# A change to a kernel

A Trainium2 kernel in raw Bass. Each change is traced through the code before it is run; then its result is given, and at the end why.

## The inputs

From the reference program:

~~~python
D_MODEL = 1024
BATCH = 1
SEQ = 2048
DEPTH = 2
EPS = 1e-6
GLA_HEADS = 4
GLA_DK = 64
GLA_DV = 128
GLA_GATE_RANK = 16
GLA_TAU = 16.0
GLA_CHUNK = 64
GLA_WIDTH = GLA_HEADS * GLA_DV
MLA_HEADS = 4
MLA_Q_RANK = 256
MLA_KV_RANK = 128
MLA_NOPE = 128
MLA_ROPE = 64
MLA_V = 128
MLA_QBLOCK = 128
MLA_WIDTH = MLA_HEADS * MLA_V
ROPE_THETA = 10000.0
SG_GROUPS = 8
SG_WIDTH = 2 * D_MODEL
SG_CHUNK = 128
N_EVEN = (DEPTH + 1) // 2
N_ODD = DEPTH // 2
EVEN_SPLITS = (GLA_HEADS * GLA_DK, GLA_HEADS * GLA_DK, GLA_WIDTH, GLA_GATE_RANK, GLA_GATE_RANK, GLA_WIDTH,
               MLA_Q_RANK, MLA_KV_RANK, MLA_ROPE, MLA_WIDTH)
EVEN_IN = sum(EVEN_SPLITS)
ODD_IN = 3 * SG_WIDTH
kernel_name = "hybrid_gla_mla_gmlp_encoder"
_drawn_inputs = setup_inputs
def setup_inputs(seed: int = 0) -> dict:
    key = jax.random.key(seed)
    ks = jax.random.split(key, 32)
    nrm = lambda k, shape, s: jax.random.normal(k, shape, jnp.float32) * s
    gain = lambda k, shape: 1.0 + nrm(k, shape, 0.02)
    D = D_MODEL
    x = nrm(ks[0], (BATCH, SEQ, D), 1.0)
    c = nrm(ks[1], (BATCH, D), 1.0)
    positions = jnp.arange(SEQ, dtype=jnp.int32)[None, :] + jax.random.randint(ks[2], (BATCH, 1), 0, 1024, jnp.int32)
    return {
        "x": x,
        "c": c,
        "positions": positions,
        "w_mod": nrm(ks[3], (DEPTH, D, 3 * D), 0.5 * D ** -0.5),
        "b_mod": nrm(ks[4], (DEPTH, 3 * D), 0.1),
        "g_pre": gain(ks[5], (DEPTH, D)),
        "g_post": gain(ks[6], (DEPTH, D)),
        "w_in_e": nrm(ks[7], (N_EVEN, D, EVEN_IN), D ** -0.5),
        "gla_w_gate_f": nrm(ks[8], (N_EVEN, GLA_GATE_RANK, GLA_HEADS * GLA_DK), GLA_GATE_RANK ** -0.5),
        "gla_b_gate_f": nrm(ks[9], (N_EVEN, GLA_HEADS * GLA_DK), 0.5),
        "gla_w_gate_b": nrm(ks[10], (N_EVEN, GLA_GATE_RANK, GLA_HEADS * GLA_DK), GLA_GATE_RANK ** -0.5),
        "gla_b_gate_b": nrm(ks[11], (N_EVEN, GLA_HEADS * GLA_DK), 0.5),
        "gla_g_norm": gain(ks[12], (N_EVEN, GLA_DV)),
        "mla_g_q": gain(ks[13], (N_EVEN, MLA_Q_RANK)),
        "mla_w_uq": nrm(ks[14], (N_EVEN, MLA_Q_RANK, MLA_HEADS * (MLA_NOPE + MLA_ROPE)), MLA_Q_RANK ** -0.5),
        "mla_g_kv": gain(ks[15], (N_EVEN, MLA_KV_RANK)),
        "mla_w_ukv": nrm(ks[16], (N_EVEN, MLA_KV_RANK, MLA_HEADS * (MLA_NOPE + MLA_V)), MLA_KV_RANK ** -0.5),
        "w_out_e": nrm(ks[17], (N_EVEN, GLA_WIDTH + MLA_WIDTH, D), (GLA_WIDTH + MLA_WIDTH) ** -0.5),
        "w_in_o": nrm(ks[18], (N_ODD, D, ODD_IN), D ** -0.5),
        "sg_g_norm": gain(ks[19], (N_ODD, SG_WIDTH)),
        "sg_b_norm": nrm(ks[20], (N_ODD, SG_WIDTH), 0.02),
        "sg_w_s": nrm(ks[21], (N_ODD, SG_GROUPS, SG_CHUNK, SG_CHUNK), SG_CHUNK ** -0.5),
        "sg_b_s": 1.0 + nrm(ks[22], (N_ODD, SG_GROUPS, SG_CHUNK), 0.1),
        "w_out_o": nrm(ks[23], (N_ODD, SG_WIDTH, D), SG_WIDTH ** -0.5),
    }
def setup_inputs(seed=0):
    import zlib
    import numpy as np
    out = dict(_drawn_inputs(seed))
    spreads = {}
    factors = {'g_pre': 3.381,
     'g_post': 6.079,
     'gla_g_norm': 8.0,
     'mla_g_q': 8.0,
     'mla_g_kv': 8.0,
     'sg_g_norm': 8.0,
     'sg_b_norm': 8.0,
     'sg_b_s': 2.708}
    for name, (base, spread) in spreads.items():
        noise = np.random.default_rng([zlib.crc32(name.encode()), seed]).standard_normal(out[name].shape)
        drawn = base * np.exp(spread * noise) if base else spread * noise
        out[name] = __import__('jax').numpy.asarray(drawn.astype(out[name].dtype))
    for name, factor in factors.items():
        out[name] = (out[name] * factor).astype(out[name].dtype)
    return out
~~~

## The kernel

This version passes the check below. Parts that the changes do not touch are left out, as marked.

~~~python
from contextlib import ExitStack
import numpy as np
import concourse.bass as bass
from concourse import mybir
F32 = mybir.dt.float32
F32R = mybir.dt.float32r
I32 = mybir.dt.int32
ALU = mybir.AluOpType
ACT = mybir.ActivationFunctionType
AX = mybir.AxisListType.X
ds = bass.ds
P = 128
D = 1024
S = 2048
KD = D // P
NT = S // P
# ... lines 17 to 20 left out
MH, NOPE, ROPE, MV = 4, 128, 64, 128
QR, KVR = 256, 128
SGW = 2048
# ... lines 24 to 32 left out
O_RKR = 2 * RANK
# ... lines 34 to 39 left out
def emit(nc, a, out):
# ... lines 41 to 46 left out
    x1 = scratch("x1", (S, D))
    gla_vs = scratch("gla_vs", (NT, P, GH * DV + 2 * DV))
    gla_a = scratch("gla_a", (NT, P, GH, P))
    sg_v = scratch("sg_v", (S, SGW))
    sgT = scratch("sgT", (CT, P, S))
    with ExitStack() as ctx:
        def sem(name):
            return ctx.enter_context(nc.semaphore(name))
        def at(name, off, shape, dt=F32):
            return nc.alloc_sbuf_tensor_at(name, shape, dt, offset=off)
        K = 1024
        base = (nc.sbuf_base + 63) // 64 * 64
        ident = at("ident", base, [P, P])
        ones = at("ones", base + 512, [P, P])
        mod_a = at("mod_a", base + 1024, [P, 2, KD])
        mod_b = at("mod_b", base + 1088, [P, 2, KD])
        cvec = at("cvec", base + 1152, [P, KD])
        gpre = at("gpre", base + 1184, [P, 2, KD])
        small = at("small", base + 1248, [P, 80])
        gate = at("gate", base + 1568, [P, 2, D])
        negh = at("negh", base + 1568 + 8 * K, [P, 16])
        zero = at("zero", base + 1632 + 8 * K, [P, 8])
        eps = small[:, 52:53]
        H0 = base + 1664 + 8 * K
        hTh = at("hTh", H0, [P, KD, S], F32R)
        hTl = at("hTl", H0 + 64 * K, [P, KD, S], F32R)
        X0 = H0 + 128 * K
        macc0 = at("macc0", X0, [P, 2 * D])
        mw0 = at("mw0", X0 + 8 * K, [P, 4, D])
        whi0 = at("whi0", X0, [P, 2, KD, P], F32R)
        wlo0 = at("wlo0", X0 + 8 * K, [P, 2, KD, P], F32R)
        wraw0 = at("wraw0", X0 + 16 * K, [P, 2, D])
        xt = at("xt", X0 + 24 * K, [P, 2, 4, D])
# ... lines 80 to 85 stand in the diff
        W0, W1 = (wraw0, whi0, wlo0), (wraw1, whi1, wlo1)
        PS = ctx.enter_context(nc.psum_tensor("PS", [P, 8, 512], F32))
# ... lines 88 to 90 left out
        def const_load(sp):
            sp.dma_start(cvec[:, :], a["cvec"]).then_inc(s_const, 16)
            sp.dma_start(ident[:, :], a["cst"][:, C_ID:C_ID + P]).then_inc(s_const, 16)
# ... lines 94 to 107 left out
        s_mod = sem("s_mod")
        def mod_rows(sp):
            for l in range(2):
                sp.dma_start(gate[:, l, :], a["gpost"][l:l + 1, :].broadcast_to([P, D])).then_inc(s_gp, 16)
            sp.wait_ge(s_mz, 1)
            sp.dma_start(macc0[0:1, :], a["bmod"][0:1, 0:2 * D]).then_inc(s_gp, 16)
        def mod_load(sp, n):
# ... lines 115 to 117 left out
            sp.dma_start(mw0[:, n % 4, :], a["wmod"][0, k * P:(k + 1) * P, half * D:(half + 1) * D]).then_inc(s_mw[n % 4], 16)
# ... lines 119 to 137 left out
        def mod_end(dve, l):
            dve.wait_ge(s_mps, l + 1)
            dve.scalar_tensor_tensor(mod_a[:, l, :], PS[:, 0, KD:2 * KD], 1.0, gpre[:, l, :], ALU.add, ALU.mult
                                     ).then_inc(s_mod, 1)
            dve.tensor_copy(mod_b[:, l, :], PS[:, 0, 0:KD]).then_inc(s_mod, 1)
        s_x = [sem("s_x0"), sem("s_x1")]
        s_sq = sem("s_sq")
        s_rs = sem("s_rs")
        s_xn = sem("s_xn")
# ... lines 147 to 162 stand in the diff
        def norm_act_front(act, g):
            act.wait_ge(s_x[g % 2], 16 * (g // 2 + 1))
            for t in range(4):
                n = 4 * g + t
# ... lines 167 to 178 stand in the diff
                act.wait_ge(s_mod, 2 * l + 2)
            if k % 2 == 0:
# ... lines 181 to 193 stand in the diff
            pool.wait_ge(s_sq, 4 * (g + 1))
            pool.tensor_scalar(small[:, r], small[:, c], 1.0 / D, EPS, ALU.mult, ALU.add).then_inc(s_rs, 1)
            pool.wait_ge(s_rs, 2 * g + 1)
            pool.tensor_tensor(small[:, r], small[:, r], negh[:, 0:4], ALU.pow).then_inc(s_rs, 1)
        def norm_pool_scale(pool, g):
            pool.wait_ge(s_rs, 2 * g + 2)
            if g:
                pool.wait_ge(s_tp, 8 * g)
# ... lines 202 to 207 stand in the diff
                k = (m + 1) % 8
                dve.wait_ge(s_tp, m + 2)
                if m % 32 == 0:
# ... lines 211 to 223 stand in the diff
            if k == 0:
# ... lines 225 to 235 stand in the diff
        s_wlo = sem("s_wlo")
        s_pb = sem("s_pb")
        s_pev = sem("s_pev")
        s_pst = [sem("s_pst0"), sem("s_pst1")]
        def tile_load(sp, name, g, i, s, w):
            sp.wait_ge(s_wlo, g + 1)
            sp.dma_start(w[0][:, s, :], a[name][ds(2 * i + s, 1), :, :].rearrange("a p f -> p (a f)")
                         ).then_inc(s_wr[s], 16)
        def tile_split(pool, g, h, s, w):
# ... lines 245 to 247 left out
            pool.wait_ge(s_pb, 16 if isinstance(g, int) and g == 2 else 4 * g + 4)
            pool.tensor_tensor(hi, w[0][:, s, :], zero[:, 0:1].broadcast_to([P, D]), ALU.add).then_inc(s_whi, 1)
            pool.wait_ge(s_whi, g + 1)
            pool.tensor_tensor(lo, w[0][:, s, :], hi.bitcast(F32), ALU.subtract).then_inc(s_wlo, 1)
        def tile_block(pe, s, tb, bank, w):
            b = slice(tb * 512, (tb + 1) * 512)
# ... lines 254 to 270 left out
        def proj_evict(act, j):
# ... lines 272 to 275 left out
            act.activation(pev[:, j % 2, :], PS[:, j % 2, :], ACT.Silu if g >= T_GZ else ACT.Copy).then_inc(s_pev, 1)
        def proj_block(pe, j):
# ... lines 278 to 280 left out
            if j < 8:
                pe.wait_ge(s_hl, 8 * (tb + 1))
# ... lines 283 to 368 left out
        def gates_load(sp):
            sp.wait_ge(s_tp, 32)
            sp.wait_ge(s_hl, 32)
            for dst, src in ((gw2[:, :], a["w2"]), (gb2[:, :], a["b2"]), (ggn[:, :], a["gnorm"]),
                             (gmask[:, :], a["cst"][:, C_MASK:C_INVF])):
                sp.dma_start(dst, src).then_inc(s_gc, 16)
# ... lines 375 to 391 left out
        def gates_act(act, i):
# ... lines 393 to 395 left out
            for u in range(2):
                act.wait_ge(s_gl, 2 * i + u + 1)
                act.activation(gt1[:, u, :], PS[:, 2 + 2 * (i % 2) + u, :], ACT.Abs, bias=gb2[:, n:n + 1]).then_inc(s_ga, 1)
# ... lines 399 to 401 left out
            act.activation(gt1[:, :, :], gt1[:, :, :], ACT.Ln, bias=1.0).then_inc(s_ga, 2)
        def gates_dve_start(dve):
            dve.wait_ge(s_tp, 32)
            dve.wait_ge(s_hl, 32)
# ... lines 406 to 410 left out
        def gates_dve(dve, i):
# ... lines 412 to 420 left out
            dve.tensor_tensor(gt2[:, :, :], gt2[:, :, :], gt1[:, :, :], ALU.subtract).then_inc(s_gmin, 2)
# ... lines 422 to 463 left out
        def level_fe(sp, t, p):
            s, tok = t % 2 * 2 + p, slice(t * P, (t + 1) * P)
# ... lines 466 to 472 left out
            sp.dma_start(l_fe[:, o + 2 * P:o + 3 * P], cumT[p, :, tok]).then_inc(s_ll[s], 16)
        def level_kq(sp, t, p):
            s, tok = t % 2 * 2 + p, slice(t * P, (t + 1) * P)
# ... lines 476 to 515 left out
        def level_pe(pe, y):
# ... lines 517 to 521 left out
            pe.sem_inc(s_mlb, 1)
# ... lines 523 to 868 left out
        def rope_keys(sp):
            for dst, r in ((kr32, 0), (krs, 1)):
                for half in range(4):
                    src = O_RKR + ROPE // 2 * ((half + r) % 2)
# ... lines 873 to 1041 left out
        def lat_pe(pe, t, part):
# ... lines 1043 to 1045 left out
            for n in LAT_USES[ph][part]:
# ... lines 1047 to 1057 left out
                if n == 0:
                    pe.wait_ge(s_psq, 2 * tb + 2)
                    for u in range(4):
                        tok = slice(u * P, (u + 1) * P)
# ... lines 1062 to 1086 left out
        def main_sp(sp):
            def load(t):
                s, tok = t % 4, slice(t * P, (t + 1) * P)
                if t >= 4:
                    sp.wait_ge(s_mo, t - 3)
                    sp.wait_ge(s_mc, t - 3)
                sp.dma_start(m_fe[:, s].rearrange("p d h c -> p (d h) c"), cumT[0:4, :, tok].rearrange("n p c -> p n c")
                             ).then_inc(s_ml[s], 16)
                sp.dma_start(m_kq[:, s].rearrange("p h w c -> p (h w) c"), projT[T_GK:T_GK + 4, :, tok].rearrange("n p c -> p n c")
                             ).then_inc(s_ml[s], 16)
                sp.dma_start(m_vs[:, s, :], gla_vs[t, :, :]).then_inc(s_ml[s], 16)
                sp.wait_ge(s_las[0], 16 * (t + 1))
                sp.wait_ge(s_las[1], 16 * (t + 1))
                sp.dma_start(attT[:, s, :, :], gla_a[t, :, :, :]).then_inc(s_ml[s], 16)
# ... lines 1101 to 1105 left out
            def store(t):
                sp.wait_ge(s_mgz, t + 1)
                sp.dma_start(mixT[0:GH, :, t * P:(t + 1) * P].rearrange("h p c -> p h c"), og[:, t % 2, :, :]
                             ).then_inc(s_mst[t % 2], 16)
# ... lines 1110 to 1336 left out
        def piece_pe(pe, h, n, bank):
# ... lines 1338 to 1343 left out
            else:
                for t in range(4):
                    tok, o = slice((4 * n - 16 + t) * P, (4 * n - 15 + t) * P), PS[:, bank, t * P:(t + 1) * P]
# ... lines 1347 to 1393 left out
        def mod1_load(sp, h, i, u):
            l, c = (0, 2 * D + u * 512) if h == MH - 1 else (1, (2 * h + u) * 512)
            sp.wait_ge(s_macc, i * 2 + (h * NT + u + 2 * KD - 1))
            sp.dma_start(mw1[:, u, :], a["wmod"][l:l + 1, ds(i * P, P), c:c + 512].rearrange("a p f -> (a p) f")).then_inc(s_mw[u], 16)
        def mod1_sum(dve, h, i, u):
# ... lines 1399 to 1403 left out
            dve.scalar_tensor_tensor(acc, mw1[:, u, :], cvec[:, ds(i, 1)], acc, ALU.mult, ALU.add).then_inc(s_macc, 1)
# ... lines 1405 to 1411 left out
        def mod1_end(dve):
            mod_end(dve, 1)
            for bank, m, j in ((1, 1, 0), (2, 1, 1), (3, 0, 0), (4, 0, 1)):
                g = gate[:, m, j * 512:(j + 1) * 512]
                dve.tensor_tensor(g, PS[:, bank, :], g, ALU.mult).then_inc(s_mod, 1)
        def attn_pe(pe):
# ... lines 1418 to 1443 left out
            def values(h, I, c):
# ... lines 1445 to 1448 left out
                for k in range(4 * c, 4 * c + 4):
                    o, tok = PS[:, 6, 0:2 * P], slice(k * P, (k + 1) * P)
# ... lines 1451 to 1454 left out
            def step(h, i, fill):
                I = i + h * NP_
                first = isinstance(i, int) and i == 0
                for u in range(2):
                    N = i * 2 + (h * NT + u)
                    turned = not (h == 0 and first and u == 0)
                    before = not (h == 0 and first)
# ... lines 1462 to 1513 left out
        def attn_act(act):
            def exps(N, i, u, b):
# ... lines 1516 to 1518 left out
                act.activation(pb_[:, u, blk(b)], PS[:, b, :], ACT.Exp, bias=nm[:, u:u + 1],
                               scale=rq2[:, 0, ds(i * 2 + u, 1)], accum_out=rs4[:, u, b:b + 1]).then_inc(s_exp, 1)
            def his(N, J, u, c):
                act.wait_ge(s_T, N * 4 + c + 9)
                act.wait_ge(s_O, J * 4 + (c + 1 if u == 0 else 4))
                act.activation(pth[:, 4 * c:4 * c + 4, u * P:(u + 1) * P], PS[:, 4 + c % 2, :].rearrange("p (k q) -> p k q", k=4),
                               ACT.Copy).then_inc(s_hi, 1)
            def step(h, i, fill):
                I = i + h * NP_
                for u in range(2):
                    N = i * 2 + (h * NT + u)
# ... lines 1530 to 1566 left out
        def attn_dve(dve):
# ... lines 1568 to 1582 left out
            def los(N, u, c):
                dve.wait_ge(s_hi, N * 4 + c + 1)
                o = slice(4 * c, 4 * c + 4), slice(u * P, (u + 1) * P)
                dve.tensor_tensor(ptl[:, o[0], o[1]], PS[:, 4 + c % 2, :].rearrange("p (k q) -> p k q", k=4),
                                  pth[:, o[0], o[1]].bitcast(F32), ALU.subtract).then_inc(s_lo, 1)
# ... lines 1588 to 1596 left out
            def step(h, i, fill):
                I = i + h * NP_
                for u in range(2):
                    N = i * 2 + (h * NT + u)
# ... lines 1601 to 1640 left out
        def attn_pool(pool):
            def split(N, I, u):
                pool.wait_ge(s_qi[u], I * 16 + 16)
                pool.wait_ge(s_S, N * 4 + 4)
                pool.tensor_tensor(qsl[:, u, 0:3:2, :], qraw[:, u, :, :],
                                   zero[:, 0:1].unsqueeze(1).broadcast_to([P, 2, P]), ALU.add).then_inc(s_q, 1)
                pool.wait_ge(s_q, N * 3 + 7)
                pool.tensor_tensor(qsl[:, u, 1, :], qraw[:, u, 0, :], qsl[:, u, 0, :].bitcast(F32), ALU.subtract).then_inc(s_q, 1)
                pool.wait_ge(s_q, N * 3 + 8)
                pool.tensor_tensor(qsl[ROPE:P, u, 2, :], qraw[ROPE:P, u, 1, :], qsl[ROPE:P, u, 2, :].bitcast(F32), ALU.subtract
                                   ).then_inc(s_q, 1)
                pool.wait_ge(s_q, N * 3 + 9)
            def diagonal(N, I, u):
                pool.wait_ge(s_rinv, N * 2 + 2)
                pool.wait_ge(s_rb, I + 1)
                pool.tensor_tensor(diag[:, u, :], ident[:, :], rinv[:, u:u + 1].broadcast_to([P, P]), ALU.mult).then_inc(s_dg, 1)
# ... lines 1657 to 1665 left out
        def attn_sp(sp):
# ... lines 1667 to 1669 left out
            def query(N, u):
                sp.wait_ge(s_q, N * 3 + 3)
                sp.dma_start(qraw[:, u, :, :], q_all[:, :, ds(N * P, P)].rearrange("w p q -> p w q")).then_inc(s_qi[u], 16)
# ... lines 1673 to 1676 left out
            def store(h, i, I):
                sp.wait_ge(s_oe, I + 2)
                sp.dma_start(mixT[h + GH, :, ds(i * (2 * P), 2 * P)], ost[:, :]
                             ).then_inc(s_ast, 16)
            def step(h, i, last):
                I = i + h * NP_
# ... lines 1683 to 1694 left out
            for h in range(MH):
                step(h, 0, False)
                with sp.Fori(1, NP_ - (h == MH - 1)) as i:
                    step(h, i, False)
            step(MH - 1, NP_ - 1, True)
            def last_store():
                store(MH - 1, NP_ - 1, MH * NP_ - 1)
                sp.wait_ge(s_ast, 16 * MH * NP_ + 16)
            return last_store
# ... lines 1704 to 1706 left out
        OX = (H0 + 64 * K, X0)
        OL = (24, 32)
        O_W = [dict(h=at("ow_h%d" % l, H0, [P, OK[l], D], F32R), lo=at("ow_l%d" % l, H0 + OK[l] * 4 * K, [P, OK[l], D], F32R),
                    f=at("of_%d" % l, OX[l], [P, OF[l], OK[l], P]), fh=at("of_h%d" % l, OX[l] + 8 * K, [P, 2, OK[l], P], F32R),
                    fl=at("of_l%d" % l, OX[l] + OL[l] * K, [P, 2, OK[l], P], F32R),
# ... lines 1712 to 1718 stand in the diff
        ossq = small[:, 50:52]
        s_owr = [sem("s_owr0"), sem("s_owr1")]
# ... lines 1721 to 1730 left out
        s_oz = sem("s_oz")
        s_ost = [sem("s_ost0"), sem("s_ost1")]
# ... lines 1733 to 1735 left out
            return (OK[0] + NT - O_G) * l + OK[l] + t - O_G
        def tile_loop(eng, step, last=NT):
# ... lines 1738 to 1744 stand in the diff
            for k in range(2):
                sp.dma_start(o["wr"][:, k, :], w[k]).then_inc(s_owr[k], 16)
            if l == 0:
                sp.wait_ge(s_macc, 2 * KD + MH * NT)
            for k in range(OK[l]):
                c = o_c(l, k)
                if k == 2 and before:
                    before()
# ... lines 1753 to 1759 left out
            def load_f(t, u):
                sp.wait_ge(s_ofl, o_f(l, t) + 1 - OF[l])
                sp.dma_start(o["f"][:, u % OF[l], :, :], feat[:, :, ds(t * P, P)].rearrange("k p c -> p k c")
                             ).then_inc(s_of[u], 16)
            def load_x(t, u):
                sp.wait_ge(s_oz, (NT * l + t) * 2 + 2)
                sp.dma_start(o["x"][:, u, :], res[ds(t * P, P), :]).then_inc(s_ox[u], 16)
            def store(t, u):
                sp.wait_ge(s_oz, (NT * l + t) * 2 + 6)
                sp.dma_start(out[ds(t * P, P), :], o["y"][:, u, :]).then_inc(s_ost[u], 16)
            def step(t, i, u):
                if not isinstance(t, int) or t < NT - 1:
                    load_f(t + 1, 1 - u)
                store(t - 2, u)
                load_x(t, u)
# ... lines 1775 to 1780 stand in the diff
                load_x(t + 2, t % 2)
                if t == 1:
                    load_f(6, 0)
# ... lines 1784 to 1794 stand in the diff
                act.wait_ge(s_owr[c % 2], 32 * (c // 2 + 1))
                act.activation(o["h"][:, k, :], o["wr"][:, c % 2, :], ACT.Copy).then_inc(s_owh, 1)
                if k >= 2:
                    act.wait_ge(s_ok, c - 1)
                act.activation(o["gh"][:, c % 2, :], o["gr"][:, c % 2, :], ACT.Copy).then_inc(s_ofh, 1)
            def split(t, i, u):
                act.wait_ge(s_of[u], (6 * l + i - 1) * 16)
                if isinstance(t, int) and t < O_G + 2:
                    if t == O_G + 1:
                        act.wait_ge(s_ok, o_c(l, OK[l]))
                else:
                    act.wait_ge(s_om, NT * l + t - 1)
                act.activation(o["fh"][:, u, :, :], o["f"][:, u % OF[l], :, :], ACT.Copy).then_inc(s_ofh, 1)
            def squares(t, i, u, bank=None):
                act.wait_ge(s_om, NT * l + t + 1)
                if l or not isinstance(t, int) or t >= 2:
                    act.wait_ge(s_ost[u], (i + NT // 2 * l) * 16)
                b = 4 * u if bank is None else bank
                act.activation(o["y"][:, u, :], PS[:, b:b + 2, :].rearrange("p b f -> p (b f)"), ACT.Square,
                               scale=D ** -0.5, accum_out=ossq[:, u:u + 1]).then_inc(s_osq, 1)
            def step(t, i, u):
                split(t, i, u)
                squares(t - 2, i - 1, u)
            split(4, 2, 0)
            squares(0, 0, 0, 0)
            squares(1, 0, 1, 2)
# ... lines 1821 to 1826 stand in the diff
            squares(NT - 2, NT // 2 - 1, 0)
            squares(NT - 1, NT // 2 - 1, 1)
        def out_pool(pool, l, between=None):
            o = O_W[l]
            for k in range(OK[l]):
                c = o_c(l, k)
                pool.wait_ge(s_ofh, o_f(l, O_G) - OK[l] + k + 1)
                pool.tensor_tensor(o["gl"][:, c % 2, :], o["gr"][:, c % 2, :], o["gh"][:, c % 2, :].bitcast(F32),
                                   ALU.subtract).then_inc(s_ofl, 1)
            def split(t, i, u):
                pool.wait_ge(s_ofh, o_f(l, t) + 1)
                pool.tensor_tensor(o["fl"][:, u, :, :], o["f"][:, u % OF[l], :, :], o["fh"][:, u, :, :].bitcast(F32),
                                   ALU.subtract).then_inc(s_ofl, 1)
            def rstd(t, i, u):
                n = NT * l + t
                pool.wait_ge(s_osq, n + 1)
                pool.tensor_tensor(ors[:, u:u + 1], ossq[:, u:u + 1], eps, ALU.add).then_inc(s_or, 1)
                pool.wait_ge(s_or, n * 2 + 1)
                pool.tensor_tensor(ors[:, u:u + 1], ors[:, u:u + 1], negh[:, 0:1], ALU.pow).then_inc(s_or, 1)
            def step(t, i, u):
                split(t, i, u)
                rstd(t - 2, i - 1, u)
            split(4, 2, 0)
            rstd(0, 0, 0)
            rstd(1, 0, 1)
            split(5, 2, 1)
            rstd(2, 1, 0)
            rstd(3, 1, 1)
            tile_loop(pool, step)
            if between:
# ... lines 1857 to 1863 stand in the diff
                dve.wait_ge(s_owh, c + 1)
                dve.tensor_tensor(o["lo"][:, k, :], o["wr"][:, c % 2, :], o["h"][:, k, :].bitcast(F32), ALU.subtract
                                  ).then_inc(s_owl, 1)
            def tile(t, i, u, bank=None):
                n, b = NT * l + t, 4 * u if bank is None else bank
                dve.wait_ge(s_or, n * 2 + 2)
                dve.scalar_tensor_tensor(o["y"][:, u, :], PS[:, b:b + 2, :].rearrange("p b f -> p (b f)"),
                                         ors[:, u:u + 1], gate[:, l, :], ALU.mult, ALU.mult).then_inc(s_oz, 1)
                dve.wait_ge(s_oz, n * 2 + 5)
                dve.wait_ge(s_ox[u], (i + NT // 2 * l) * 16 + 16)
# ... lines 1874 to 1879 stand in the diff
            if between:
                between()
            tile(NT - 2, NT // 2 - 1, 0)
            tile(NT - 1, NT // 2 - 1, 1)
        def out_pe(pe, l):
            w = O_W[l]
            if l == 0:
                pe.wait_ge(s_mod, 8)
            for k in range(OK[l]):
# ... lines 1889 to 1891 left out
                for t in range(O_G):
                    tok = slice(t * P, (t + 1) * P)
                    for half in range(2):
                        o, f = PS[:, 2 * t + half, :], slice(half * 512, half * 512 + 512)
                        pe.matmul(o, w["gh"][:, c % 2, tok], w["h"][:, k, f], start=(k == 0), stop=False)
                        pe.matmul(o, w["gh"][:, c % 2, tok], w["lo"][:, k, f], start=False, stop=False)
# ... lines 1898 to 1903 left out
            pe.sem_inc(s_ok, 1)
            def tile(t, u):
                n = NT * l + t
                pe.wait_ge(s_ofl, o_f(l, t) + 1)
                if isinstance(t, int):
                    pe.wait_ge(s_oz, (NT * l + 2 * u) * 2 + 6)
                else:
                    pe.wait_ge(s_oz, n * 2 + 2)
                for k in range(OK[l]):
                    for half in range(2):
                        o, c = PS[:, 4 * u + half, :], slice(half * 512, half * 512 + 512)
                        pe.matmul(o, w["fh"][:, u, k, :], w["h"][:, k, c], start=(k == 0), stop=False)
                        pe.matmul(o, w["fh"][:, u, k, :], w["lo"][:, k, c], start=False, stop=False)
                        mm = pe.matmul(o, w["fl"][:, u, k, :], w["h"][:, k, c], start=False, stop=(k == OK[l] - 1))
                mm.then_inc(s_om, 1)
            for u in range(2):
                tile(O_G + u, u)
            with pe.Fori(O_G // 2 + 1, NT // 2) as i:
                for u in range(2):
                    tile(i * 2 + u, u)
        NV = SGW // 512
        vsr = at("vsr", X0, [P, KD, 512])
        vsh = at("vsh", X0 + 16 * K, [P, KD, 512], F32R)
# ... lines 1927 to 1935 stand in the diff
        s_vk = sem("s_vk")
        s_vp = sem("s_vp")
        s_vev = sem("s_vev")
# ... lines 1939 to 1989 stand in the diff
            dve.wait_ge(s_vbn, NV * NT + 4)
            for t in range(NT):
                dve.bn_aggr(vmv[:, t, :], vst[:, t, :, :].rearrange("p n s -> p (n s)")).then_inc(s_vs, 1)
            dve.wait_ge(s_vs, NT + 2)
            dve.scalar_tensor_tensor(vnm[:, :], vmv[:, :, 0], -1.0, vrs[:, :], ALU.mult, ALU.mult).then_inc(s_vs, 1)
        def v_pool(pool):
            pool.wait_ge(s_vs, NT)
            pool.tensor_scalar(vrs[:, :], vmv[:, :, 1], EPS, None, ALU.add).then_inc(s_vs, 1)
# ... lines 1998 to 2022 stand in the diff
        vm = at("vm", X0 + 4 * K, [P, NT, P])
        sw = at("sw", X0 + 12 * K, [P, SG_G * P])
# ... lines 2025 to 2041 left out
        def uz_sp(sp):
            for j in range(4):
                sp.wait_ge(s_vst[j], E_vst + 16 * NV * NT // 4 + 1)
            sp.wait_ge(s_vp, NV * NT)
            for dst, src in ((sw[:, :], a["sgw"]), (sbs[:, :], a["sgbs"].broadcast_to([P, SG_G * P])),
                             (sgg[:, :], a["sgg"]), (sgb[:, :], a["sgb"])):
                sp.dma_start(dst, src).then_inc(s_uc, 16)
            for s in range(2):
                tile_load(sp, "wuz", N_TILES + s, 0, s, W1)
            def load_v(c):
                sp.wait_ge(s_um, E_um + c * 4)
                sp.dma_start(vm[:, :, :], sg_v[:, ds(c * P, P)].rearrange("(t p) c -> p t c", p=P)).then_inc(s_uv, 16)
            def store(c):
                sp.wait_ge(s_umz, E_umz + c * 4 + 6)
                sp.dma_start(sgT[ds(c, 1), :, :].rearrange("a p f -> p (a f)"), mT[:, :]).then_inc(s_ust, 16)
# ... lines 2057 to 2115 left out
        def uz_pe(pe):
# ... lines 2117 to 2121 left out
            pe.wait_ge(s_vev, NV * NT + 2)
            with pe.Fori(0, CT // 2) as grp:
                for half in range(2):
# ... lines 2125 to 2129 left out
                    for t in range(NT):
# ... lines 2131 to 2133 left out
                        mm = pe.matmul(PS[:, 4 + t // 4, t % 4 * P:t % 4 * P + P], vm[:, t, :], sw[:, ds(grp * P, P)],
# ... lines 2135 to 2143 left out
        def _(sp):
            start_sp(sp)
            proj_sp(sp)
# ... lines 2147 to 2156 stand in the diff
            out_sp(sp, 1, out, before=last_store)
            for u in range(2):
                sp.wait_ge(s_ost[u], 16 * NT)
        @block.gpsimd
        def _(pool):
            const_pool(pool)
            pool.sem_inc(s_wlo, 2)
            pool.wait_ge(s_set, 4)
            start_pool(pool)
            proj_pool(pool)
            main_pool(pool)
# ... lines 2168 to 2178 stand in the diff
        @block.scalar
        def _(act):
            const_act(act)
            start_act(act)
            proj_act(act)
# ... lines 2184 to 2196 stand in the diff
            out_act(act, 1)
        @block.vector
        def _(dve):
# ... lines 2200 to 2202 left out
            dve.sem_inc(s_lo, 2)
            dve.sem_inc(s_oe, 1)
            dve.sem_inc(s_rz, 1)
# ... lines 2206 to 2215 stand in the diff
            uz_dve(dve)
            out_dve(dve, 1)
        @block.tensor
        def _(pe):
            pe.sem_inc(s_pb, 8)
# ... lines 2221 to 2223 left out
            pe.sem_inc(s_S, 8)
            pe.sem_inc(s_T, 8)
# ... lines 2226 to 2235 stand in the diff
def lay_out(x, c, positions, w_mod, b_mod, g_pre, g_post, w_in_e, gla_w_gate_f, gla_b_gate_f,
            gla_w_gate_b, gla_b_gate_b, gla_g_norm, mla_g_q, mla_w_uq, mla_g_kv, mla_w_ukv, w_out_e,
# ... lines 2238 to 2240 left out
    def tile(w, cols):
        return w[:, cols].reshape(-1, P, len(cols)).transpose(1, 0, 2).reshape(P, -1)
    we = np.concatenate([w_in_e[0], np.zeros((D, 1), f)], axis=1)
# ... lines 2244 to 2272 left out
        "wv": c_(np.stack([tile(w_in_o[0], SGW + 512 * n + r(512)) for n in range(4)])),
# ... lines 2274 to 2290 left out
~~~

## The check

Each version is built for the chip and then run in the instruction-level simulator with its race detector on. The run must end, and the outputs must be finite and agree with the reference within bounds. A version can fail by a data race, a semaphore race, a deadlock, NaN or inf, wrong values, a read of memory that it has not written, or a refusal by the build. The simulator fills memory that was never written with NaN and refuses most reads of bytes that still belong to an earlier tile.

## Change 1, to the kernel above

~~~diff
--- before.py
+++ after.py
@@ -80,6 +80,10 @@
         pev = at("pev", X0 + 56 * K, [P, 2, 512])
         nt32 = at("nt32", X0 + 60 * K, [P, 4, 512])
         ndiag = at("ndiag", X0 + 68 * K, [P, 4, P])
+        xt4 = at("xt4", H0 + 112 * K, [P, 4, D])
+        xt5 = at("xt5", X0, [P, 4, D])
+        nt1 = at("nt1", X0 + 58 * K, [P, 4, 512])
+        junk1 = at("junk1", X0 + 66 * K, [P, D])
         wraw1 = at("wraw1", X0 + 24 * K, [P, 2, D])
         whi1 = at("whi1", X0 + 32 * K, [P, 2, KD, P], F32R)
         wlo1 = at("wlo1", X0 + 40 * K, [P, 2, KD, P], F32R)
@@ -147,16 +151,21 @@
         s_tp = sem("s_tp")
         s_hh = sem("s_hh")
         s_hl = sem("s_hl")
+        def x_tile(g, t):
+            return xt[:, g % 2, t, :] if g < 4 else (xt4 if g == 4 else xt5)[:, t, :]
         def norm_load(sp, l, groups):
             src = a["x"] if l == 0 else x1
             for g in groups:
                 q = g % 4
-                if g >= 2:
+                if l == 0 and g >= 2:
                     sp.wait_ge(s_tp, 8 * (g - 1))
+                if g >= 6:
+                    sp.wait_ge(s_tp, 8 * g)
                 if l:
                     for u in range(2):
                         sp.wait_ge(s_ost[u], 32 * (q + 1))
-                sp.dma_start(xt[:, g % 2, :, :], src[q * 512:(q + 1) * 512, :].rearrange("(t p) d -> p t d", p=P)
+                dst = xt[:, g % 2, :, :] if l == 0 else (xt4 if g == 4 else xt5)[:, :, :]
+                sp.dma_start(dst, src[q * 512:(q + 1) * 512, :].rearrange("(t p) d -> p t d", p=P)
                              ).then_inc(s_x[g % 2], 16)
         s_h32 = [sem("s_h32a"), sem("s_h32d")]
         junk = hTl[:, 6:8, 3 * 512:4 * 512]
@@ -167,12 +176,15 @@
                 if n:
                     act.wait_ge(s_sq, n)
                 c = 32 + 4 * (g % 2) + t
-                act.activation(junk, xt[:, g % 2, t, :].rearrange("p (a b) -> p a b", a=2), ACT.Square,
+                act.activation(junk if g < 4 else junk1[:, :].rearrange("p (a b) -> p a b", a=2),
+                               x_tile(g, t).rearrange("p (a b) -> p a b", a=2), ACT.Square,
                                accum_out=small[:, c:c + 1]).then_inc(s_sq, 1)
         def h_block(m):
             return (m % 8, slice((m // 8 % 4) * 512, (m // 8 % 4 + 1) * 512))
         def h_bank(m):
-            return 2 + m % 32 % 6
+            return (2, 3, 6, 7, 4, 5)[m % 32 % 6]
+        def nt(l):
+            return nt1 if l else nt32
         def norm_act(act, m):
             l, (k, b) = m // 32, h_block(m)
             if m % 32 == 0:
@@ -181,13 +193,13 @@
                 act.wait_ge(s_tp, m + 1)
                 if m >= 4:
                     act.wait_ge(s_hl, m - 3)
-                act.activation(nt32[:, m % 4, :], PS[:, h_bank(m), :], ACT.Identity, bias=mod_b[:, l, k:k + 1],
+                act.activation(nt(l)[:, m % 4, :], PS[:, h_bank(m), :], ACT.Identity, bias=mod_b[:, l, k:k + 1],
                                scale=mod_a[:, l, k:k + 1]).then_inc(s_h32[0], 1)
                 act.activation(hTh[:, k, b], PS[:, h_bank(m), :], ACT.Identity, bias=mod_b[:, l, k:k + 1],
                                scale=mod_a[:, l, k:k + 1]).then_inc(s_hh, 1)
             else:
                 act.wait_ge(s_h32[1], m // 2 + 1)
-                act.activation(hTh[:, k, b], nt32[:, m % 4, :], ACT.Copy).then_inc(s_hh, 1)
+                act.activation(hTh[:, k, b], nt(l)[:, m % 4, :], ACT.Copy).then_inc(s_hh, 1)
         def norm_pool_front(pool, g):
             c = slice(32 + 4 * (g % 2), 36 + 4 * (g % 2))
             r = slice(40 + 4 * (g % 2), 44 + 4 * (g % 2))
@@ -202,6 +214,11 @@
             for t in range(4):
                 r = 40 + 4 * (g % 2) + t
                 pool.tensor_tensor(ndiag[:, t, :], ident[:, :], small[:, r:r + 1].broadcast_to([P, P]), ALU.mult).then_inc(s_xn, 1)
+        def norm_dve_scale(dve, g):
+            dve.wait_ge(s_rs, 2 * g + 2)
+            for t in range(4):
+                r = 40 + 4 * (g % 2) + t
+                dve.tensor_scalar(x_tile(g, t), x_tile(g, t), small[:, r:r + 1], None, ALU.mult).then_inc(s_xn, 1)
         def norm_dve(dve, g):
             l = g // 4
             for m in range(8 * g, 8 * g + 8, 2):
@@ -211,13 +228,13 @@
                     dve.wait_ge(s_mod, 2 * l + 2)
                 if m >= 4:
                     dve.wait_ge(s_hl, m - 2)
-                dve.tensor_scalar(nt32[:, (m + 1) % 4, :], PS[:, h_bank(m + 1), :], mod_a[:, l, k:k + 1], mod_b[:, l, k:k + 1],
+                dve.tensor_scalar(nt(l)[:, (m + 1) % 4, :], PS[:, h_bank(m + 1), :], mod_a[:, l, k:k + 1], mod_b[:, l, k:k + 1],
                                   ALU.mult, ALU.add).then_inc(s_h32[1], 1)
                 for n in (m, m + 1):
                     k, b = h_block(n)
                     dve.wait_ge(s_h32[n % 2], n // 2 + 1)
                     dve.wait_ge(s_hh, n + 1)
-                    dve.tensor_tensor(hTl[:, k, b], nt32[:, n % 4, :], hTh[:, k, b].bitcast(F32), ALU.subtract
+                    dve.tensor_tensor(hTl[:, k, b], nt(l)[:, n % 4, :], hTh[:, k, b].bitcast(F32), ALU.subtract
                                       ).then_inc(s_hl, 1)
         def norm_pe(pe, m):
             g, k = m // 8, m % 8
@@ -225,11 +242,14 @@
                 pe.wait_ge(s_xn, 4 * (g + 1))
             if m % 32 >= 6:
                 pe.wait_ge(s_hl, m - 5)
-            elif m == 34:
+            elif m == 36:
                 pe.wait_ge(s_oz, 2 * NT + 4)
             for t in range(4):
-                mm = pe.matmul(PS[:, h_bank(m), t * P:(t + 1) * P], xt[:, g % 2, t, k * P:(k + 1) * P], ndiag[:, t, :],
-                               start=True, stop=True)
+                o, x = PS[:, h_bank(m), t * P:(t + 1) * P], x_tile(g, t)[:, k * P:(k + 1) * P]
+                if g < 4:
+                    mm = pe.matmul(o, x, ndiag[:, t, :], start=True, stop=True)
+                else:
+                    mm = pe.transpose(o, x, ident[:, :])
             mm.then_inc(s_tp, 1)
         s_wr = [sem("s_wr0"), sem("s_wr1")]
         s_whi = sem("s_whi")
@@ -1712,7 +1732,7 @@
                     gh=at("og_h%d" % l, OX[l] + (OL[l] + 8) * K, [P, 2, 512], F32R),
                     gl=at("og_l%d" % l, OX[l] + (OL[l] + 12) * K, [P, 2, 512], F32R),
                     x=at("oxt%d" % l, OX[l] + (40, 48)[l] * K, [P, 2, D]),
-                    y=at("oy%d" % l, X0 + (8, 56)[l] * K, [P, 2, D]),
+                    y=at("oy%d" % l, X0 + (48, 56)[l] * K, [P, 2, D]),
                     wr=at("owr%d" % l, X0 + (60, 24)[l] * K, [P, 2, D]),
                     gr=at("ogr%d" % l, X0 + (56, 64)[l] * K, [P, 2, 512])) for l in range(2)]
         ors = small[:, 48:50]
@@ -1738,7 +1758,7 @@
             with eng.Fori(O_G // 2 + 1, last // 2) as i:
                 for u in range(2):
                     step(i * 2 + u, i, u)
-        def out_sp(sp, l, out, between=None, before=None):
+        def out_sp(sp, l, out, between=None, before=None, after=None):
             feat, res, w, o = (mixT, sgT)[l], (a["x"], x1)[l], a[("woe", "woo")[l]], O_W[l]
             if l == 0:
                 sp.wait_ge(s_kp, 8 * MH)
@@ -1775,6 +1795,8 @@
             load_f(4, 0)
             load_x(0, 0)
             load_x(1, 1)
+            if after:
+                after()
             load_f(5, 1)
             for t in range(O_G):
                 store(t, t % 2)
@@ -1784,11 +1806,11 @@
             tile_loop(sp, step, NT - 4)
             for t in range(NT - 4, NT):
                 step(t, t // 2, t % 2)
-                if between and t in (NT - 4, NT - 1):
-                    between(t == NT - 1)
+                if between and t in (NT - 4, NT - 3):
+                    between(t - NT + 4)
             for t in (NT - 2, NT - 1):
                 store(t, t % 2)
-        def out_act(act, l, between=None):
+        def out_act(act, l, between=None, after=None):
             o = O_W[l]
             for k in range(OK[l]):
                 c = o_c(l, k)
@@ -1821,6 +1843,8 @@
             split(5, 2, 1)
             squares(2, 1, 0, 4)
             squares(3, 1, 1, 6)
+            if after:
+                after()
             tile_loop(act, step)
             if between:
                 between()
@@ -1857,7 +1881,7 @@
                 between()
             rstd(NT - 2, NT // 2 - 1, 0)
             rstd(NT - 1, NT // 2 - 1, 1)
-        def out_dve(dve, l, between=None):
+        def out_dve(dve, l, between=None, after=None):
             o = O_W[l]
             for k in range(OK[l]):
                 c = o_c(l, k)
@@ -1874,6 +1898,8 @@
                 dve.tensor_tensor(o["y"][:, u, :], o["y"][:, u, :], o["x"][:, u, :], ALU.add).then_inc(s_oz, 1)
             for t in range(O_G):
                 tile(t, t // 2, t % 2, 2 * t)
+            if after:
+                after()
             with dve.Fori(O_G // 2, NT // 2 - 1) as i:
                 for u in range(2):
                     tile(i * 2 + u, i, u)
@@ -1927,9 +1953,9 @@
         vsl = at("vsl", X0 + 32 * K, [P, KD, 512], F32R)
         vev = at("vev", X0 + 48 * K, [P, 4, 512])
         vst = at("vst", X0 + 56 * K, [P, NT, NV, 6])
-        vmv = at("vmv", X0 + 66 * K, [P, NT, 2])
-        vrs = at("vrs", X0 + 66 * K + 128, [P, NT])
-        vnm = at("vnm", X0 + 66 * K + 192, [P, NT])
+        vmv = at("vmv", X0 + 57 * K + 512, [P, NT, 2])
+        vrs = at("vrs", X0 + 70 * K, [P, NT])
+        vnm = at("vnm", X0 + 70 * K + 64, [P, NT])
         s_vr = sem("s_vr")
         s_vhi = sem("s_vhi")
         s_vlo = sem("s_vlo")
@@ -1939,51 +1965,93 @@
         s_vbn = sem("s_vbn")
         s_vst, E_vst = s_lk, 8 * NT
         s_vs = sem("s_vs")
+        def v_load(sp, n):
+            if isinstance(n, int) and n == 0:
+                sp.wait_ge(s_mod, 8)
+            else:
+                sp.wait_ge(s_vlo, n * KD)
+            sp.dma_start(vsr[:, :, :], a["wv"][ds(n, 1), :, :].rearrange("a p (k c) -> (a p) k c", k=KD)).then_inc(s_vr, 16)
         def v_sp(sp):
-            def load(n):
-                sp.wait_ge(s_vlo, n * KD)
-                sp.dma_start(vsr[:, :, :], a["wv"][ds(n, 1), :, :].rearrange("a p (k c) -> (a p) k c", k=KD)).then_inc(s_vr, 16)
-            def stores(n):
+            def store(n, t):
+                sp.wait_ge(s_vev, n * NT + t + 3)
+                sp.dma_start(sg_v[t * P:(t + 1) * P, ds(n * 512, 512)], vev[:, t % 4, :]).then_inc(s_vst[t % 4], 16)
+            norm_load(sp, 1, (6,))
+            for t in range(4):
+                store(0, t)
+            norm_load(sp, 1, (7,))
+            for t in range(4, 8):
+                store(0, t)
+            sp.wait_ge(s_tp, 64)
+            v_load(sp, 1)
+            for t in range(8, NT):
+                store(0, t)
+            with sp.Fori(1, NV - 1) as n:
+                v_load(sp, n + 1)
                 for t in range(NT):
-                    sp.wait_ge(s_vev, n * NT + t + 3)
-                    sp.dma_start(sg_v[t * P:(t + 1) * P, ds(n * 512, 512)], vev[:, t % 4, :]).then_inc(s_vst[t % 4], 16)
-            load(0)
-            with sp.Fori(0, NV - 1) as n:
-                load(n + 1)
-                stores(n)
-            stores(NV - 1)
+                    store(n, t)
+            for t in range(NT):
+                store(NV - 1, t)
+        def v_act_split(act, n):
+            act.wait_ge(s_vr, n * 16 + 16)
+            for k in range(KD):
+                act.wait_ge(s_vk, n * KD + k + 1)
+                act.activation(vsh[:, k, :], vsr[:, k, :], ACT.Copy).then_inc(s_vhi, 1)
         def v_act(act):
-            def split(n):
-                act.wait_ge(s_vr, n * 16 + 16)
-                for k in range(KD):
-                    act.wait_ge(s_vk, n * KD + k + 1)
-                    act.activation(vsh[:, k, :], vsr[:, k, :], ACT.Copy).then_inc(s_vhi, 1)
             def evac(n, t):
                 act.wait_ge(s_vp, n * NT + t + 1)
                 act.wait_ge(s_vbn, n * NT + t + 1)
                 act.wait_ge(s_vst[t % 4], n * 64 + E_vst + 16 * (t // 4) + 1)
                 act.activation(vev[:, t % 4, :], PS[:, t % 2, :], ACT.Gelu).then_inc(s_vev, 1)
-            split(0)
-            with act.Fori(0, NV - 1) as n:
+            for m in range(32, 48):
+                norm_act(act, m)
+            for u in range(2):
+                act.wait_ge(s_ost[u], 8 * NT)
+            for g in (6, 7):
+                t0 = 4 * (g - 6)
+                evac(0, t0)
+                evac(0, t0 + 1)
+                norm_act_front(act, g)
+                evac(0, t0 + 2)
+                evac(0, t0 + 3)
+                for m in range(8 * g, 8 * g + 8):
+                    norm_act(act, m)
+            for t in range(8, NT - 1):
+                evac(0, t)
+            v_act_split(act, 1)
+            evac(0, NT - 1)
+            with act.Fori(1, NV - 1) as n:
                 for t in range(NT - 1):
                     evac(n, t)
-                split(n + 1)
+                v_act_split(act, n + 1)
                 evac(n, NT - 1)
             for t in range(NT):
                 evac(NV - 1, t)
+        def v_dve_split(dve, n):
+            for k in range(KD):
+                dve.wait_ge(s_vhi, n * KD + k + 1)
+                dve.tensor_tensor(vsl[:, k, :], vsr[:, k, :], vsh[:, k, :].bitcast(F32), ALU.subtract).then_inc(s_vlo, 1)
         def v_dve(dve):
-            def split(n):
-                for k in range(KD):
-                    dve.wait_ge(s_vhi, n * KD + k + 1)
-                    dve.tensor_tensor(vsl[:, k, :], vsr[:, k, :], vsh[:, k, :].bitcast(F32), ALU.subtract).then_inc(s_vlo, 1)
             def stats(n, t):
                 dve.wait_ge(s_vev, n * NT + t + 3)
                 dve.bn_stats(vst[:, t, ds(n, 1), :].rearrange("p a s -> p (a s)"), vev[:, t % 4, :]).then_inc(s_vbn, 1)
-            split(0)
-            with dve.Fori(0, NV - 1) as n:
+            for g in (4, 5):
+                norm_dve(dve, g)
+            for g in (6, 7):
+                t0 = 4 * (g - 6)
+                stats(0, t0)
+                stats(0, t0 + 1)
+                norm_dve_scale(dve, g)
+                stats(0, t0 + 2)
+                stats(0, t0 + 3)
+                norm_dve(dve, g)
+            for t in range(8, NT - 1):
+                stats(0, t)
+            v_dve_split(dve, 1)
+            stats(0, NT - 1)
+            with dve.Fori(1, NV - 1) as n:
                 for t in range(NT - 1):
                     stats(n, t)
-                split(n + 1)
+                v_dve_split(dve, n + 1)
                 stats(n, NT - 1)
             for t in range(NT):
                 stats(NV - 1, t)
@@ -1998,25 +2066,40 @@
             pool.wait_ge(s_vs, NT + 1)
             pool.tensor_tensor(vrs[:, :], vrs[:, :], negh[:, 0:NT], ALU.pow).then_inc(s_vs, 1)
         def v_pe(pe):
-            with pe.Fori(0, NV) as n:
-                for t in range(NT):
-                    pe.wait_ge(s_vev, n * NT + t + 1)
-                    tok, o = slice(t * P, (t + 1) * P), PS[:, t % 2, :]
-                    for k in range(KD):
-                        if t == 0:
-                            pe.wait_ge(s_vlo, n * KD + k + 1)
-                        pe.matmul(o, hTh[:, k, tok], vsh[:, k, :], start=(k == 0), stop=False)
-                        pe.matmul(o, hTh[:, k, tok], vsl[:, k, :], start=False, stop=False)
-                        mm = pe.matmul(o, hTl[:, k, tok], vsh[:, k, :], start=False, stop=(k == KD - 1))
-                        if t == NT - 1:
-                            if k < KD - 1:
-                                mm.then_inc(s_vk, 1)
-                            else:
-                                mm.then_inc(s_vp, 1)
-                        elif k == KD - 1:
+            def tile(n, t):
+                pe.wait_ge(s_vev, n * NT + t + 1)
+                tok, o = slice(t * P, (t + 1) * P), PS[:, t % 2, :]
+                for k in range(KD):
+                    if t == 0:
+                        pe.wait_ge(s_vlo, n * KD + k + 1)
+                    pe.matmul(o, hTh[:, k, tok], vsh[:, k, :], start=(k == 0), stop=False)
+                    pe.matmul(o, hTh[:, k, tok], vsl[:, k, :], start=False, stop=False)
+                    mm = pe.matmul(o, hTl[:, k, tok], vsh[:, k, :], start=False, stop=(k == KD - 1))
+                    if t == NT - 1:
+                        if k < KD - 1:
+                            mm.then_inc(s_vk, 1)
+                        else:
                             mm.then_inc(s_vp, 1)
+                    elif k == KD - 1:
+                        mm.then_inc(s_vp, 1)
+            def last(n):
                 pe.wait_ge(s_vp, n * NT + NT)
                 pe.sem_inc(s_vk, 1)
+            for m in range(32, 48):
+                norm_pe(pe, m)
+            for t in range(NT):
+                if t % 4 == 0:
+                    pe.wait_ge(s_hl, 8 * (t // 4 + 5))
+                tile(0, t)
+                if t in (3, 7):
+                    g = t // 4 + 6
+                    for m in range(8 * g, 8 * g + 8):
+                        norm_pe(pe, m)
+            last(0)
+            with pe.Fori(1, NV) as n:
+                for t in range(NT):
+                    tile(n, t)
+                last(n)
         uT = at("uT", X0 + 48 * K, [P, S])
         mT = at("mT", X0 + 56 * K, [P, S])
         zT = at("zT", X0, [P, 2, 512])
@@ -2147,10 +2230,9 @@
             main_sp(sp)
             sp.sem_inc(s_ast, 16)
             last_store = attn_sp(sp)
-            out_sp(sp, 0, x1, lambda j: norm_load(sp, 1, (4 + j,)), last_store)
-            norm_load(sp, 1, range(6, 8))
             for j in range(4):
                 sp.sem_inc(s_vst[j], 1)
+            out_sp(sp, 0, x1, lambda j: norm_load(sp, 1, (4 + j,)), last_store, lambda: v_load(sp, 0))
             v_sp(sp)
             sp.sem_inc(s_ust, 1)
             last_store = uz_sp(sp)
@@ -2168,11 +2250,9 @@
             pool.sem_inc(s_q, 6)
             pool.sem_inc(s_dg, 2)
             attn_pool(pool)
-            out_pool(pool, 0, lambda: (norm_pool_front(pool, 4), norm_pool_scale(pool, 4), norm_pool_front(pool, 5)))
-            norm_pool_scale(pool, 5)
+            out_pool(pool, 0, lambda: (norm_pool_front(pool, 4), norm_pool_front(pool, 5)))
             for g in (6, 7):
                 norm_pool_front(pool, g)
-                norm_pool_scale(pool, g)
             v_pool(pool)
             uz_pool(pool)
             out_pool(pool, 1)
@@ -2184,13 +2264,8 @@
             main_act(act)
             act.sem_inc(s_exp, 4)
             attn_act(act)
-            out_act(act, 0, lambda: (norm_act_front(act, 4), norm_act_front(act, 5)))
-            for g in range(4, 8):
-                for m in range(8 * g, 8 * g + 8):
-                    norm_act(act, m)
-                if g < 6:
-                    norm_act_front(act, g + 2)
             act.sem_inc(s_vev, 2)
+            out_act(act, 0, lambda: (norm_act_front(act, 4), norm_act_front(act, 5)), lambda: v_act_split(act, 0))
             v_act(act)
             act.sem_inc(s_uz, 4)
             uz_act(act)
@@ -2206,10 +2281,8 @@
             attn_dve(dve)
             dve.sem_inc(s_umu, 1)
             dve.sem_inc(s_oz, 4)
-            out_dve(dve, 0)
-            for g in range(4, 8):
-                norm_dve(dve, g)
             dve.sem_inc(s_vbn, 4)
+            out_dve(dve, 0, lambda: (norm_dve_scale(dve, 4), norm_dve_scale(dve, 5)), lambda: v_dve_split(dve, 0))
             v_dve(dve)
             dve.sem_inc(s_ume, 4)
             dve.sem_inc(s_umz, 2)
@@ -2226,10 +2299,8 @@
             pe.sem_inc(s_O, 4)
             pe.sem_inc(s_rb, 1)
             attn_pe(pe)
+            pe.sem_inc(s_vk, 8)
             out_pe(pe, 0)
-            for m in range(32, 64):
-                norm_pe(pe, m)
-            pe.sem_inc(s_vk, 8)
             v_pe(pe)
             uz_pe(pe)
             out_pe(pe, 1)
~~~

### Trace

1. Hunks in order.
- New tensors: `xt4` at H0+112K (16K), `xt5` at X0 (16K), `nt1` at X0+58K (8K), `junk1` at X0+66K (4K).
- `norm_load`: layer 1 drops the old `s_tp` wait, gains one for g>=6, and has new destinations.
- Square scratch, `h_bank` order (2,3,6,7,4,5) and `nt(l)` change.
- `norm_dve_scale` is new and increments `s_xn`. `norm_pe` transposes for g>=4, and its `s_oz` wait moves from m=34 to m=36.
- `oy0` moves to X0+48K. `out_sp`, `out_act` and `out_dve` get `after`; the SP `between` now runs at t=12 and 13.
- `vmv` goes to X0+57.5K, `vrs` to X0+70K, `vnm` to X0+70K+64.
- The v phase interleaves groups 6 and 7 with column block n=0. The pre-increments of `s_vst`, `s_vev`, `s_vbn`, `s_vk` move ahead of `out_*`.

2. Space. `vnm` is 64 bytes and ends at X0+71808. X0 = base+1664+8192+131072 = base+140928, so the end is base+212736. 208 KiB is 212992, which leaves 256 bytes for `base`. Before, `ndiag` ended at base+212608. The growth over the printed tensors is 128 bytes. `nc.sbuf_base` and the left-out tensors are not visible, so a small risk of refusal stays open.

3. X0 map for the v phase: `vsr`/`xt5` 0-16K, `vsh` 16-32K, `vsl` 32-48K, `vev` 48-56K, `vst` 56K plus 16*4*6*4=1536 bytes to 57.5K, `vmv` 128 bytes after it, `nt1` 58-66K, `junk1` 66-70K, `vrs` from 70K. Only `vsr`/`xt5` share bytes. Layer 0 out keeps `y` 48-56K, `gr` 56-60K, `wr` 60-68K, clear of `vsr`, `vsh`, `vsl`.

4. Can `v_load(sp, 0)` overwrite live attention data at X0? It follows `last_store` (all `s_ast`), `load_f(4,0)` with s_ofl >= 8+1-OF = 7, and `sp.wait_ge(s_mod, 8)`. `s_mod` reaches 8 (2+2+4) only at the end of `mod1_end`. The attention buffers' addresses are left out, but their consumers have finished by those waits. `v_act_split(0)` follows squares(3), hence PE's out matmuls. Closed on the printed lines.

5. Does `norm_load(5)` overwrite `vsr` before block 0 is split? It waits s_ost[u] >= 64, so tiles 0..7 are stored. DVE runs `after()` between tiles 3 and 4, and tile 4 onward must finish for those stores. `v_dve_split` itself waits on `s_vhi` from ACT. The Trainium skill gives VectorE and ScalarE strict FIFO queues. Both reads precede the load.

6. `xt5` again: g=6 waits s_tp >= 48, so groups 4 and 5 are transposed. g=7 waits 56. `v_load(sp, 1)` follows `sp.wait_ge(s_tp, 64)`. ACT's Square and DVE's scale precede each transpose through `s_sq`, `s_rs`, `s_xn`. Closed.

7. `xt4` lies on hTl k=6,7 (H0+112K to 128K), and group 4 writes hTl while `xt4` is being read. hTl[:,6,0:512] is H0+112..114K, which is xt4 t=0 columns 0..511, used by k=0..3 (m=32..35). hTl[:,7,0:512] is 120..122K, t=2 columns 0..511, also k=0..3. These writes come at m=38 and 39, after s_tp has passed 38. The columns that PE reads for m=39, 896..1023, lie for t=0 at 115.5..116K, which is block 1. Block 1 is written by group 5 at m=46,47, after s_tp >= 40. Closed by DVE's `s_tp` wait m+2, which stands ahead of its hTl writes for m and m+1.

8. `xt4` against layer 0 out buffers: f from H0+64K, fh 72K, fl 88K, gh/gl 96-104K, x 104-112K. It begins at 112K. hTl k=5 covers `x`; DVE reads x in tile 15, PE waits for s_oz >= 36 at m=36, and DVE writes hTl k=5 at m=37, after its `s_tp` wait for 38. hTh covers the out weights, read by PE, whose matmuls complete in program order before m=32.

9. PSUM. After out, tile 14 used banks 0,1 and tile 15 banks 4,5. m=32..35 use 2,3,6,7, whose tiles 1 and 3 were evicted before PE's wait s_oz >= 32 at tile 15. m=36 takes bank 4 after s_oz >= 36 = 4+2*16, so tile 15 is done; this also frees banks 0,1 for v tile 0. Reuse six later: m=38 waits s_hl >= 33, m=48 (bank 4) waits 43 with previous user m=42. Correct.

10. Does `pe.transpose(o, x, ident)` keep the value? Old form: x.T times diag(rstd). Now DVE scales the rows in place and the transpose is x.T @ identity; fp32 in and out is legal. DVE waits s_rs >= 2g+2. `s_xn` still gains four per group, so 4*(g+1) holds: 20 for g=4, 32 for g=7.

11. Cycle near the end of out 0? SP at t=12 loads group 4 needing s_ost 32; at t=13 group 5 needing 64; both refer to older tiles. ACT finishes split(15), squares(13), then fronts 4,5. Pool does fronts 4,5, then rstd(14). DVE scales 4,5 and then runs tile(14). No engine waits on something behind its own wait.

12. `vev` over `oy0`: ACT waits s_ost[u] >= 8*16 = 128 (eight stores of 16) before evac(0,0). SP issued stores 14 and 15 before `v_sp`. Closed.

13. Interleave, n=0. PE: norms 32..47, tiles 0..3, norms 48..55, tiles 4..7, norms 56..63, tiles 8..15. Tile 2 needs s_vev 3, given by evac 0. Front 6 needs load 6, issued after s_tp 48. Scale 6 sits after stats 1; PE's tile 3 needs s_vev 4 only. evac(0,4) needs s_vst[0] >= 128+16+1 = 145: store(0,0), issued before load 7. evac(0,8) needs 161: store(0,4), issued after load 7, whose s_tp 56 does not depend on it. `s_hl` waits 40,48,56,64 match the token blocks.

14. Handover to n=1: split(1) needs s_vr 32 and s_vk 9+k, which tile(0,15) gives per k, with the eighth from `last(0)`. DVE runs split(1) before stats(0,15), as ACT does before evac(0,15). Middle trip n=2: load 3 waits s_vlo 24. The last trip n=3 loads nothing more.

15. Moved pre-increments: `s_vst` is `s_lk` at 128, whose level-phase waits lie before attention. `s_vev`, `s_vbn`, `s_vk` have no printed waits inside out 0 except the intended ones. `small` columns for g=6 are rewritten after scale(4), through s_tp and s_sq.

16. `vmv` now lies under `mT` (56-64K). Its last reader is DVE's `vnm` op, just before `uz_dve`; the uz writer of `mT` is left out. `vst` already lay there, read slightly earlier.

17. Weighing: no printed line produces a fault. The riskiest access is the hTl write over `xt4`, closed by the column arithmetic in step 7; next is `xt5` over `vsr`, closed by `s_ost` and s_tp 64. Residual risk is the 128 bytes past X0+70K and the unseen uz layout. The forecast is a pass.

Verdict before the run: it passes the check (chance of passing: 84 in 100).

### Result

The version passed the check. It also gave the right result on a Trainium2 chip.

## Why change 1 passed

A near version failed with a data race:

~~~text
RaceCondition: Single-core race (core 0)
WRITE(vev_187) without proper synchronization with prior op READ(oy0_170) that updates s_ost0 to 128, but this WRITE only waited on s_ost0 >= 112. The prior op is SDMA packets on HWDGE queue of SP (qSPDynamicHW) engines 0,1,2,3,4,5,6,7,8,9,10,11,12,13,14,15 (#779 on engine 0).
Prior Instruction I-1782 :  SP DMACopy wait:S[s_oz]>=34 out=[dt.float32@x1_set+1835008:[[1024, 128], [1, 1024]]] in=[dt.float32@oy0_170_set:[[2048, 128], [1, 1024]]] queue=qSPDynamicHW mode=Copy oob_is_err=True cce_op=AluOpType.bypass single_packet=False ant_dge_precooked=True  update:S[s_ost0]+=16
[cut]
~~~

From that version to this one:

~~~diff
--- before.py
+++ after.py
@@ -2005,4 +2005,6 @@
             for m in range(32, 48):
                 norm_act(act, m)
+            for u in range(2):
+                act.wait_ge(s_ost[u], 8 * NT)
             for g in (6, 7):
                 t0 = 4 * (g - 6)
~~~

The easiest place to break is the reuse of one address range. The change puts layer 0's `y` at `X0 + 48K`, exactly where `vev` lies. SP's stores to `x1` still read `y` when the next phase starts.

`squares(NT - 2, NT // 2 - 1, 0)` waits for `s_ost[0]` at 7*16 = 112, which covers the store of tile 12. `evac(0, 0)` itself waits on `s_vp`, `s_vbn` and `s_vst[0]`, and none of these counts an `x1` store. PE's `pe.wait_ge(s_oz, 2 * NT + 4)` shows only that DVE has finished writing `y`, not that the DMA has read it. `norm_load` waits for 128 only at group 7, after SP has issued block stores 0 to 3.

The added `act.wait_ge(s_ost[u], 8 * NT)` asks for 128, eight stores of 16 on each semaphore, so tiles 14 and 15 have left `y`.

The near version lacks these two lines, and its message names this pair: WRITE(`vev`) against READ(`oy0`), needed 128, had 112. The prior DMA waits for `s_oz` at 34 = 14*2+6 and writes at 1835008 = 14*128*1024, so it is tile 14's store. The rule comes from the message; the DMA page agrees that only the full increment shows completion.

The trace in hindsight. The forecast was right. Step 12 decided it: it found `vev` over `oy0` and closed it with 128 = 8*16 before `evac(0, 0)`. Step 17 ranks the `hTl` write over `xt4` and `vsr` under `xt5` as riskiest and leaves step 12 out; the near run shows step 12's pair was the tight one. Steps 4, 15 and 16 rested partly on left-out attention, level and uz lines, and step 2 on an unprinted `nc.sbuf_base`. The pass settles the space doubt of step 2. It shows no fault from those unseen layouts in the simulator, and the reported chip run gave the right result.

To carry over. When a buffer that a store DMA reads is moved onto one that another engine writes in the next phase, check that the writer is ordered after the last store's completion, for instance by a wait for its full completion count, itself or through another engine that has waited for it, and does not rest only on the count left by its own previous reuse wait.
